# A change to a kernel

A Trainium2 kernel in raw Bass. Each change is traced through the code before it is run; then its result is given, and at the end why.

## The inputs

From the reference program:

~~~python
D_MODEL = 1024
BATCH = 1
SEQ = 256
DEPTH = 2
CHUNK = 64
Q_BLOCK = 128
PLE_DIM = 256
MLA_HEADS = 16
MLA_Q_LORA = D_MODEL // 2
MLA_KV_LORA = D_MODEL // 4
MLA_NOPE = 128
MLA_ROPE = 64
MLA_V = 128
ROPE_THETA = 10000.0
GLA_HEADS = 4
GLA_QK = D_MODEL // 2
GLA_VD = D_MODEL
GLA_DK = GLA_QK // GLA_HEADS
GLA_DV = GLA_VD // GLA_HEADS
GLA_GATE_RANK = 16
GLA_TAU = 16.0
D_FF = 2816
CONV_W = 3
N_MLA = (DEPTH + 1) // 2
N_GLA = DEPTH // 2
DN_ALPHA = (2 * DEPTH) ** 0.25
DN_BETA = (8 * DEPTH) ** -0.25
EPS = 1e-5
NEG_INF = -1e30
N_META = 16
N_A = DEPTH // 2
N_B = DEPTH - N_A
N_HEADS = 8
HEAD_DIM = D_MODEL // N_HEADS
CONV_WIDTH = 3
BLOCK = 128
PAD = (-N_META) % BLOCK
LN_EPS = 1e-5
DEEPNORM_ALPHA = (2 * DEPTH) ** 0.25
DEEPNORM_BETA = (8 * DEPTH) ** -0.25
NEG_INF_2 = -1e30
_drawn_inputs = setup_inputs
def setup_inputs(seed=0):
    out = dict(first_inputs(seed))
    for name, value in second_inputs(seed + 1).items():
        if name != "x":
            out[name + "_2"] = value
    return out
def setup_inputs(seed=0):
    import zlib
    import numpy as np
    out = dict(_drawn_inputs(seed))
    spreads = {}
    factors = {'mla_q_norm': 8.0,
     'mla_kv_norm': 8.0,
     'mla_w_uk': 2.784,
     'gla_b_a': 5.992,
     'gla_o_norm': 33.534,
     'ln1_g': 3.667,
     'ln1_b': 3.928,
     'ln2_g': 3.893,
     'ln2_b': 3.982,
     'ffn_conv_b': 8.0,
     'ple_b_gate': 54.844,
     'f_bias_2': 60.552}
    for name, (base, spread) in spreads.items():
        noise = np.random.default_rng([zlib.crc32(name.encode()), seed]).standard_normal(out[name].shape)
        drawn = base * np.exp(spread * noise) if base else spread * noise
        out[name] = __import__('jax').numpy.asarray(drawn.astype(out[name].dtype))
    for name, factor in factors.items():
        out[name] = (out[name] * factor).astype(out[name].dtype)
    return out
~~~

## The kernel

This version passes the check below. Parts that the changes do not touch are left out, as marked.

~~~python
from contextlib import ExitStack
import numpy as np
import concourse.bass as bass
from concourse import mybir
F32 = mybir.dt.float32
F32R = mybir.dt.float32r
I32 = mybir.dt.int32
ALU = mybir.AluOpType
ACT = mybir.ActivationFunctionType
AX_X = mybir.AxisListType.X
P = 128
D = 1024
KD = D // P
SEQ = 256
META = 16
T = META + SEQ
TOK = slice(META, T)
# ... lines 18 to 20 left out
BANKS = 4
SLOTS = 7
AHEAD = 4
CHUNK = 64
ALPHA = 4 ** 0.25
EPS = 1e-5
NEG = -1e30
# ... lines 28 to 33 left out
PHASES = [("mla_in", 7)]
# ... lines 35 to 42 left out
BASE = {}
UNITS = 0
for _name, _n in PHASES:
    BASE[_name] = UNITS
    UNITS += _n
LN = {"mla": 0, "ffn0": 1, "gla": 2, "ffn1": 3, "ffn2": 4, "conv": 5, "ffn3": 6, "ffn4": 7, "att": 8, "ffn5": 9}
# ... lines 49 to 57 left out
CONV_FFNS = (0, 1)
# ... lines 59 to 68 left out
CCOL = {}
# ... lines 70 to 73 left out
def token_blocks(cw):
    if cw.start:
        return [(META, P), (META + P, P)]
    return [(0, 96), (88, 96), (176, 96)]
def ffn_cols(f):
    return slice(0, T) if f in (2, 3) else TOK
def build(nc, stream, xT, metaT, pT, pos, params, consts, causal, wa2, out):
    ctx = ExitStack()
    with ctx:
        def sb(name, shape, dt=F32):
            return ctx.enter_context(nc.sbuf_tensor(name, shape, dt))
        def sem(name):
            return ctx.enter_context(nc.semaphore(name))
# ... lines 87 to 102 left out
        acc1 = sb("acc1", [P, T])
        acc2 = sb("acc2", [P, T])
        par = sb("par", [P, NPAR])
        con = sb("con", [P, NCON])
        ones = sb("ones", [P, P])
# ... lines 108 to 111 left out
        ps = ctx.enter_context(nc.psum_tensor("ps", [P, 8, 512], F32))
# ... lines 113 to 119 left out
        ident = con[:, CCOL["ident"]:CCOL["ident"] + P]
# ... lines 121 to 127 left out
        sq = view(work, 6016, KD, T)
# ... lines 129 to 132 left out
        c_sq = view(work, 0, 6, SEQ)
# ... lines 134 to 183 left out
        row_mean = cols[:, 20:23]
        row_var = cols[:, 24:27]
# ... lines 186 to 190 left out
        unit_done = sem("unit_done")
        in_x, in_meta, in_pos, in_par, in_con, in_p, in_causal, in_wa2, out_done = (
            sem(n) for n in ("in_x", "in_meta", "in_pos", "in_par", "in_con", "in_p", "in_causal", "in_wa2", "out_done"))
# ... lines 194 to 200 left out
        dve_step = sem("dve_step")
        pool_step = sem("pool_step")
        y_ready = sem("y_ready")
        sq_ready = sem("sq_ready")
        sums_ready = sem("sums_ready")
        stats_ready = sem("stats_ready")
        mean_ready = sem("mean_ready")
        rstd_ready = sem("rstd_ready")
        mean_spread = sem("mean_spread")
        rstd_spread = sem("rstd_spread")
# ... lines 211 to 213 left out
        normed = sem("normed")
        x_ready = sem("x_ready")
        rope_arg = sem("rope_arg")
        rope_tab = sem("rope_tab")
# ... lines 218 to 223 stand in the diff
        c_spread = sem("c_spread_rstd")
# ... lines 225 to 249 left out
        pp_copied = sem("pp_copied")
# ... lines 251 to 292 left out
        cq_ready = sem("cq_ready")
# ... lines 294 to 299 stand in the diff
            for i in range(n):
                body(base + i, (base + i) % BANKS, i, i // 2, i % BANKS)
        block = ctx.enter_context(nc.Block())
        @block.sync
        def _(sp):
# ... lines 305 to 307 left out
            sp.dma_start(x[:, :, TOK], xT.rearrange("(k p) t -> p k t", p=P)).then_inc(in_x, 16)
            for u in range(SLOTS):
                load(u)
            for u in range(SLOTS, UNITS):
                sp.wait_ge(unit_done, u - SLOTS + 1)
                load(u)
            for n in range(KD):
                sp.wait_ge(x_ready, 9 * (KD - 2) + n + 1)
                sp.dma_start(out[n * P:(n + 1) * P, :], x[:, n, TOK]).then_inc(out_done, 16)
            sp.wait_ge(out_done, 16 * KD)
        @block.scalar
        def _(act):
# ... lines 320 to 323 left out
            def hi_next(u):
                hi(u + AHEAD)
            steps = [0]
            def link(ins):
                steps[0] += 1
                ins.then_inc(act_step, 1)
                act.wait_ge(act_step, steps[0])
            def squares(k, tiles, cols):
                for n in tiles:
                    act.wait_ge(y_ready, KD * k + n + 1)
                    nc.scalar.activation(sq[:, n, cols], y[:, n, cols], ACT.Square).then_inc(sq_ready, 1)
            cell = [0]
            def spare(func):
                at = cell[0]
                cell[0] += 1
# ... lines 339 to 352 stand in the diff
                        nc.scalar.activation(a_hi[:, n, cw], y[:, n, cw], ACT.Identity, scale=pcol("ln_g", KD * k + n),
                                             bias=pcol("ln_b", KD * k + n)).then_inc(x_hi_ready, 1)
            def exponentials(a, w0, w1, sm):
                at = 4 * (a % 2)
                act.wait_ge(maxed, a + 1)
                for b, part in ((0, slice(0, w0)), (1, slice(w0, w0 + w1))):
                    nc.scalar.activation(sm[:, a % 2, part], sm[:, a % 2, part], ACT.Exp,
                                         bias=cols[:, at + b:at + b + 1],
                                         accum_out=cols[:, at + 2 + b:at + 3 + b]).then_inc(exped, 1)
# ... lines 362 to 375 left out
            def ffn(f):
# ... lines 377 to 379 left out
                def up(u, slot, i, j, r):
                    jb = r // 2
                    if conv:
                        act.wait_ge(unit_done, u + 1)
                        tap, done = ((f_tg, gate_tap), (f_tu, up_tap))[r % 2]
                        nc.scalar.activation(tap[:, jb, 0:n_cols], ps[:, slot, 0:n_cols], ACT.Identity,
                                             scale=par[:, bass.ds(COL["conv_w"] + (3 * f + 2) * 2 * NF + i, 1)],
                                             bias=par[:, bass.ds(COL["conv_b"] + f * 2 * NF + i, 1)]).then_inc(done, 1)
# ... lines 388 to 392 left out
                    else:
                        hi_next(u)
                        if r % 2 == 0:
                            act.wait_ge(unit_done, u + 1)
                            nc.scalar.activation(f_act[:, jb, 0:n_cols], ps[:, slot, 0:n_cols], ACT.Silu).then_inc(gated, 1)
# ... lines 398 to 401 left out
                def down(u, slot, i, j, r):
# ... lines 403 to 423 stand in the diff
                    act.wait_ge(unit_done, u + n + 1)
                    nc.scalar.activation(f_act[:, n % 2, 0:SEQ], ps[:, slot, 0:SEQ], ACT.Sigmoid,
# ... lines 426 to 436 left out
            def plain(phase, k, cw, per=1):
# ... lines 438 to 446 stand in the diff
            act.dma_start(con[:, :], consts).then_inc(in_con, 16)
# ... lines 448 to 459 left out
            act.wait_ge(rope_arg, 1)
# ... lines 461 to 466 stand in the diff
                if n < 6:
                    nc.scalar.activation(c_raw[:, n, :], ps[:, (u + n) % BANKS, 0:SEQ], ACT.Copy).then_inc(c_copied, 1)
# ... lines 469 to 481 stand in the diff
                    if what == "v":
                        for t in range(2):
                            exponentials(8 * half + t, 128, 256, sm_m)
                    for i in range(n):
                        u = BASE[f"{phase}{half}"] + i
                        slot = u % BANKS
# ... lines 488 to 491 left out
                        elif what == "qr":
                            nc.scalar.activation(qr_raw[:, 2 * i:2 * i + 2, :].rearrange("p a b -> p (a b)"),
                                                 ps[:, slot, :], ACT.Copy).then_inc(qr_copied, 1)
                        elif what == "kn":
                            for b, bank in enumerate((slot, 6 + i)):
                                nc.scalar.activation(
                                    kn[:, 4 * i + 2 * b:4 * i + 2 * b + 2, :].rearrange("p a b -> p (a b)"),
                                    ps[:, bank, :], ACT.Copy).then_inc(k_copied, 1)
                        else:
                            for m, bank in enumerate((slot, 6 + i)):
                                nc.scalar.activation(vm[:, m, 512 * i:512 * i + 512], ps[:, bank, :],
# ... lines 503 to 514 stand in the diff
            u = BASE["gla_a"]
            act.wait_ge(unit_done, u + 1)
            nc.scalar.activation(g_aT[0:32, :], ps[0:32, u % BANKS, 0:SEQ], ACT.Identity,
# ... lines 518 to 570 left out
            for b in range(2):
# ... lines 572 to 578 left out
                nc.scalar.activation(g_var[:, two, :], g_var[:, two, :], ACT.Sqrt).then_inc(go_std, 1)
# ... lines 580 to 583 left out
            layer_norm(LN["gla"], TOK)
# ... lines 585 to 591 stand in the diff
            layer_norm(LN["ffn2"], slice(0, T))
            for i in range(24):
                u, n = BASE["conv_in"] + i, i // 3
                act.wait_ge(unit_done, u + 1)
                if i % 3 == 0:
                    nc.scalar.activation(f_tg[:, n % 2, :], ps[:, u % BANKS, 0:T], ACT.Copy).then_inc(cg_copied, 1)
# ... lines 598 to 605 left out
            for n in range(8):
                u = BASE["kv_k"] + n
                act.wait_ge(unit_done, u + 1)
                nc.scalar.activation(k_sh[:, n, :], ps[:, u % BANKS, 0:T], ACT.Copy).then_inc(ks_copied, 1)
# ... lines 610 to 635 left out
            for i in range(-2, 9):
# ... lines 637 to 648 left out
                if i + 5 < 8:
# ... lines 650 to 658 stand in the diff
            ffn(5)
            layer_norm(LN["ffn5"], TOK)
        @block.gpsimd
        def _(pool):
            steps = [0]
            def sums(k, tiles, cw):
                for n in range(1, tiles):
                    pool.wait_ge(y_ready, KD * k + n + 1)
                    pool.wait_ge(sq_ready, KD * k + n + 1)
                    last = n == tiles - 1
                    for acc, src in ((acc1, y), (acc2, sq)):
                        first = src[:, 0, cw] if n == 1 else acc[:, cw]
                        ins = nc.gpsimd.tensor_tensor(acc[:, cw], first, src[:, n, cw], ALU.add)
                        ins.then_inc(sums_ready if last else pool_step, 1)
# ... lines 673 to 678 stand in the diff
                    for t in range(8):
# ... lines 680 to 686 stand in the diff
                if u < UNITS:
# ... lines 688 to 690 left out
            def lo_next(u):
                lo(u + AHEAD)
            steps = [0]
            def link(*ins):
                steps[0] += 1
                ins[-1].then_inc(dve_step, 1)
                dve.wait_ge(dve_step, steps[0])
            def residual(k, n, bank, cw):
                nc.vector.scalar_tensor_tensor(y[:, n, cw], x[:, n, cw], ALPHA, ps[:, bank, 0:cw.stop - cw.start],
                                               ALU.mult, ALU.add).then_inc(y_ready, 1)
            def layer_norm(k, cw, split):
                n_cols = cw.stop - cw.start
                blocks, rows = len(token_blocks(cw)), token_blocks(cw)[0][1]
                mean, spread = row_mean[0:rows, 0:blocks], row_var[0:rows, 0:blocks]
                dve.wait_ge(stats_ready, k + 1)
                nc.vector.tensor_scalar(mean, ps[0:rows, 6, 0:blocks], 1.0 / D, None, ALU.mult).then_inc(mean_ready, 1)
                dve.wait_ge(mean_ready, k + 1)
                link(nc.vector.tensor_tensor(spread, mean, mean, ALU.mult))
                link(nc.vector.scalar_tensor_tensor(spread, ps[0:rows, 6, 4:4 + blocks], 1.0 / D, spread, ALU.mult, ALU.subtract))
                nc.vector.tensor_scalar(spread, spread, 0.0, EPS, ALU.max, ALU.add).then_inc(var_ready, 1)
                def less_mean(n):
# ... lines 712 to 740 stand in the diff
                a = first + t
                at, bank = 4 * (a % 2), 4 + a % 2
# ... lines 743 to 776 left out
            def ffn(f):
# ... lines 778 to 814 left out
                def down(u, slot, i, j, r):
# ... lines 816 to 826 left out
                if conv:
                    split_p(f)
# ... lines 829 to 841 stand in the diff
                nc.vector.tensor_tensor(mask_c[:, t, 144:416], ps[:, 4 + t % 4, 0:T], mask_a[:, 144:416], ALU.add).then_inc(mask_ready, 1)
            def embedding(l):
                lo_next(BASE[f"proj{l}"] + 1)
                dve.wait_ge(pp_copied, 4 * (l + 1))
                u = BASE[f"gate{l}"]
                for n in range(KD):
                    dve.wait_ge(sig_ready, KD * l + n + 1)
                    link(nc.vector.tensor_tensor(f_act[:, n % 2, 0:SEQ], f_act[:, n % 2, 0:SEQ], pp[:, n, :], ALU.mult))
                    nc.vector.tensor_tensor(x[:, n, TOK], x[:, n, TOK], f_act[:, n % 2, 0:SEQ], ALU.add).then_inc(px_ready, 1)
# ... lines 851 to 868 left out
            def plain(phase, k, cw, per=1):
                n_units = dict(PHASES)[phase]
                early = 3 if per == 1 else 0
                for i in range(early):
                    lo_next(BASE[phase] + i)
# ... lines 874 to 883 stand in the diff
            nc.vector.memset(krm.rearrange("p a b -> p (a b)"), 0.0).then_inc(zeroed, 1)
# ... lines 885 to 912 left out
            dve.wait_ge(meta_split, 1)
# ... lines 914 to 920 stand in the diff
            nc.vector.tensor_scalar(row_c[:, 2:4], ps[:, 6, 2:4], 1.0 / 256, EPS, ALU.mult, ALU.add).then_inc(c_var, 1)
# ... lines 922 to 924 left out
            for n in range(7):
# ... lines 926 to 929 left out
                if n > 0:
# ... lines 931 to 936 stand in the diff
            nc.vector.tensor_tensor(kr_raw, kr_raw, cosT, ALU.mult)
            link(nc.vector.tensor_tensor(qr_t[:, 0, :], ps[:, 7, 0:SEQ], sinT, ALU.mult))
            dve.wait_ge(zeroed, 3)
            nc.vector.tensor_tensor(krm[0:64, 0, :], kr_raw[0:64, :], qr_t[0:64, 0, :], ALU.add).then_inc(kr_ready, 1)
            nc.vector.tensor_tensor(krm[64:P, 1, :], kr_raw[64:P, :], qr_t[64:P, 0, :], ALU.add).then_inc(kr_ready, 1)
            for half in range(2):
# ... lines 943 to 946 left out
                for i in range(2):
                    dve.wait_ge(qr_swapped, 2 * half + i + 1)
                    for n in (2 * i, 2 * i + 1):
                        at = (n % 2) * SEQ
                        nc.vector.tensor_tensor(qr_t[:, n, :], ps[:, 4 + i, at:at + SEQ], sinT, ALU.mult)
                        link(nc.vector.tensor_tensor(qr[:, n, :], qr_raw[:, n, :], cosT, ALU.mult))
                        nc.vector.tensor_tensor(qr[:, n, :], qr[:, n, :], qr_t[:, n, :], ALU.add).then_inc(qr_ready, 1)
# ... lines 954 to 957 left out
                for i in range(2):
                    lo_next(BASE[f"mla_v{half}"] + i)
                attention(8 * half, 8, H_SPLIT["mla"] + 8 * half, 8 * half, 128, 256, sm_m, mask_m, True)
# ... lines 961 to 967 stand in the diff
                lo_next(BASE["gla_a"] + i)
# ... lines 969 to 1024 left out
                    nc.vector.tensor_tensor(h_lo[:, n, TOK], g_h[:, n % 2, :], h_hi[:, n, TOK].bitcast(F32),
                                            ALU.subtract).then_inc(h_split, 1)
# ... lines 1027 to 1033 stand in the diff
            layer_norm(LN["ffn2"], slice(0, T), "ln4")
            for n in range(8):
# ... lines 1036 to 1048 left out
                nc.vector.tensor_tensor(f_h[:, nb, :], ps[:, (u + 2) % BANKS, 0:T], f_tu[:, nb, :], ALU.mult).then_inc(hc_ready, 1)
# ... lines 1050 to 1088 left out
            u = BASE["att_o"]
            for i in range(4):
                dve.wait_ge(unit_done, u + 2 * (i // 2) + 2)
                nc.vector.scalar_tensor_tensor(y[:, i, TOK], x[:, i, TOK], ALPHA, ps[:, i // 2, (i % 2) * SEQ:(i % 2 + 1) * SEQ],
# ... lines 1093 to 1101 stand in the diff
        @block.tensor
        def _(pe):
            def three(dst, wh, wl, xh, xl, first, last):
                nc.tensor.matmul(dst, wh, xh, start=first, stop=False, skip_group_check=True)
# ... lines 1106 to 1109 left out
            def keep_busy(n, bank=5):
                for _ in range(n):
                    nc.tensor.matmul(ps[:, bank, 0:P], ones[:, :], ones[:, :], start=True, stop=True, skip_group_check=True)
# ... lines 1113 to 1120 left out
            def opening(phase, cw, src_hi, src_lo, split, count, n_units):
                base = BASE[phase]
                pe.wait_ge(w_lo_ready, base + n_units)
                for k in range(KD):
                    pe.wait_ge(split, count + k + 1)
                    for u in range(base, base + n_units):
                        ins = three(ps[:, u % BANKS, 0:cw.stop - cw.start], *tile(u, k), src_hi[:, k, cw],
                                    src_lo[:, k, cw], k == 0, k == KD - 1)
                        if k == KD - 1:
                            ins.then_inc(unit_done, 1)
# ... lines 1131 to 1166 stand in the diff
                    pe.wait_ge(mask_ready, t - 3)
                nc.tensor.matmul(ps[:, 4 + t % 4, 0:T], ident[0:8, t:t + 1].to_broadcast([8, P]), neg_c[0:8, :],
                                 start=True, stop=True, skip_group_check=True).then_inc(q_spread, 1)
# ... lines 1170 to 1175 left out
            def ffn(f, src_hi, src_lo, x_stage):
# ... lines 1177 to 1189 left out
                for half in range(2):
                    bank = 4 * (1 - half)
                    def down(u, slot, i, j, r):
# ... lines 1193 to 1204 left out
                    for kk in range(2):
                        for q in range(4):
# ... lines 1207 to 1213 stand in the diff
                    pe.wait_ge(h_split, base + NF)
                    for q in range(4):
                        for v in range(closing):
                            for kk in range(2):
                                k = NF - 2 * (closing - v) + kk
                                ins = three(ps[:, bank + q, 0:n_cols], *tile(u + v, 4 * kk + q), h_hi[:, k, cw],
                                            h_lo[:, k, cw], False, v == closing - 1 and kk == 1)
                            if q == 3:
# ... lines 1222 to 1246 stand in the diff
                    pe.wait_ge(turned_sb, a + 1)
# ... lines 1248 to 1250 left out
                    nc.tensor.matmul(ps[:, a % 2, 0:SEQ], v0, pt[:, a % 2, 0:SEQ], start=True, stop=False,
                                     skip_group_check=True)
                    ins = nc.tensor.matmul(ps[:, a % 2, P:SEQ], v1, pt[:, a % 2, SEQ:384], start=False, stop=True,
                                           skip_group_check=True)
# ... lines 1255 to 1269 left out
                mix(n_heads - 1)
# ... lines 1271 to 1282 stand in the diff
            nc.tensor.matmul(ps[:, 7, 0:SEQ], swap, kr_raw, start=True, stop=True).then_inc(kr_swapped, 1)
            keep_busy(2)
# ... lines 1285 to 1290 left out
            for half in range(2):
                pe.wait_ge(c_split, 4)
                if half:
                    pe.wait_ge(h_split, H_SPLIT["mla"] + 8)
# ... lines 1295 to 1326 left out
                def mla_scores(t, bank):
                    for b, at, width in ((0, 0, P), (1, P, SEQ)):
# ... lines 1329 to 1332 left out
                        ins = nc.tensor.matmul(dst, qr[:, t // 2, block_q], krm[:, t % 2, 0:width], start=False, stop=True,
                                               skip_group_check=True)
# ... lines 1335 to 1340 left out
                for i in range(2):
                    u = BASE[f"mla_v{half}"] + i
                    pe.wait_ge(w_lo_ready, u + 1)
                    for m in range(2):
                        tokens = slice(META + m * P, META + (m + 1) * P)
# ... lines 1346 to 1354 left out
            pe.wait_ge(h_split, H_SPLIT["ffn0"])
# ... lines 1356 to 1372 stand in the diff
            pe.wait_ge(x_split, X_SPLIT["ln2"])
            whole(TOK, b_hi, b_lo)(BASE["gla_a"], BASE["gla_a"] % BANKS, 0, 0, 0)
            def by_token(phase, i, first_bank):
                u = BASE[phase] + i
                slot = u % BANKS
                pe.wait_ge(w_lo_ready, u + 1)
                for kk in range(2):
                    k = 2 * (i % 4) + kk
                    for m in range(2):
                        tokens = slice(META + m * P, META + (m + 1) * P)
# ... lines 1383 to 1416 left out
            for n in range(8):
# ... lines 1418 to 1429 left out
                else:
# ... lines 1431 to 1433 left out
                    for t in range(8):
                        ins = nc.tensor.matmul(ps[:, 6 + c % 2, t * CHUNK:(t + 1) * CHUNK],
                                               g_S[:, t // 2, (t % 2) * P:(t % 2 + 1) * P],
                                               g_q[:, t // 2, CHUNK * c:CHUNK * (c + 1)], start=True, stop=True,
                                               skip_group_check=True)
# ... lines 1439 to 1443 left out
            for b in range(2):
                for bank, src in ((4 + b, g_o), (6 + b, g_osq)):
                    for hd in (0, 1):
                        for v in range(2):
                            ins = nc.tensor.matmul(ps[:, bank, hd * 256:(hd + 1) * 256], ones[:, :],
                                                   src[:, 4 * b + 2 * hd + v, :], start=v == 0, stop=v == 1,
                                                   skip_group_check=True)
                ins.then_inc(go_sums, 1)
# ... lines 1452 to 1470 stand in the diff
                if n >= 2:
                    pe.wait_ge(vs_copied, 2 * (n - 1))
                for at, first, rows in ((0, 0, META), (P, META, P), (2 * P, META + P, P)):
# ... lines 1474 to 1482 left out
            whole(slice(0, T), a_hi, a_lo)(u, u % BANKS, 0, 0, 0)
# ... lines 1484 to 1490 stand in the diff
                pe.wait_ge(x_split, X_SPLIT["ln7"] + k + 1)
# ... lines 1492 to 1534 left out
            def att_out(t):
# ... lines 1536 to 1539 left out
                for n in range(4):
                    at = (n % 2) * SEQ
# ... lines 1542 to 1558 left out
            pe.wait_ge(h_split, H_SPLIT["ffn5"])
            for n in range(4, 8):
                pe.wait_ge(w_lo_ready, u_o + n + 1)
# ... lines 1562 to 1570 stand in the diff
def _units(tiles):
# ... lines 1572 to 1583 left out
    for half in (slice(0, 8), slice(8, 16)):
# ... lines 1585 to 1656 left out
    first = np.where(np.arange(META + P)[None, :] <= META + q, 0.0, NEG)
    second = np.where(np.arange(T)[None, :] <= META + P + q, 0.0, NEG)
# ... lines 1659 to 1685 left out
~~~

## The check

Each version is built for the chip and then run in the instruction-level simulator with its race detector on. The run must end, and the outputs must be finite and agree with the reference within bounds. A version can fail by a data race, a semaphore race, a deadlock, NaN or inf, wrong values, a read of memory that it has not written, or a refusal by the build. The simulator fills memory that was never written with NaN and refuses most reads of bytes that still belong to an earlier tile.

## Change 1, to the kernel above

~~~diff
--- before.py
+++ after.py
@@ -218,6 +218,7 @@
         mla_mask = sem("mla_mask")
         c_copied = sem("c_copied")
         c_sums = sem("c_sums")
+        c_pooled = sem("c_pooled")
         c_var = sem("c_var")
         c_std = sem("c_std")
         c_rstd = sem("c_rstd")
@@ -294,6 +295,7 @@
         cq_copied = sem("cq_copied")
         aq_copied = sem("aq_copied")
         cols_of = {name: slice(0, T) if name in ("ffn2", "conv", "ffn3") else TOK for name in LN}
+        pooled_of = {name: 8 if name in ("ffn0", "ffn1") else 7 for name in LN}
         def each_unit(phase, body, n=None, first=0):
             n = n or dict(PHASES)[phase]
             base = BASE[phase] + first
@@ -339,14 +341,15 @@
                 nc.scalar.activation(idle[0:1, at:at + 1], ones1[0:1, 0:1], func)
             def warm(func):
                 spare(func)
-            def layer_norm(k, cw):
+            def layer_norm(k, cw, after=None):
                 blocks, rows = len(token_blocks(cw)), token_blocks(cw)[0][1]
-                warm(ACT.Sqrt)
                 act.wait_ge(var_ready, k + 1)
                 nc.scalar.activation(row_var[0:rows, 0:blocks], row_var[0:rows, 0:blocks], ACT.Sqrt).then_inc(std_ready, 1)
+                if after is not None:
+                    hi_next(after)
                 for n in range(KD):
                     act.wait_ge(normed, KD * k + n + 1)
-                    if k == 9 or n >= 2:
+                    if k == 9 or n >= 1:
                         nc.scalar.activation(x[:, n, cw], y[:, n, cw], ACT.Identity, scale=pcol("ln_g", KD * k + n),
                                              bias=pcol("ln_b", KD * k + n)).then_inc(x_ready, 1)
                     if k < 9:
@@ -403,21 +406,28 @@
                     hi_next(u)
                 warm(ACT.Gelu_apprx_tanh if conv else ACT.Silu)
                 each_unit(f"up{f}", up)
+                warm(ACT.Sqrt)
                 if conv:
                     split_p(f)
-                for half in range(2):
-                    last = BASE[f"down{f}"] + 11 * half + 10
-                    each_unit(f"down{f}", down, 10, 11 * half)
-                    squares(LN[f"ffn{f}"], range(4 * half, 4 * half + 4), cw)
+                k = LN[f"ffn{f}"]
+                last = BASE[f"down{f}"] + 21
+                each_unit(f"down{f}", down, 10)
+                squares(k, range(4), cw)
+                hi_next(BASE[f"down{f}"] + 10)
+                each_unit(f"down{f}", down, 10, 11)
+                if conv:
                     hi_next(last)
+                squares(k, (4, 5), cw)
+                hi_next(last + 1 if conv else last)
+                squares(k, (6, 7), cw)
             def projected(l, i):
                 u = BASE[f"proj{l}"] + i
                 act.wait_ge(unit_done, u + 1)
                 for b in range(2):
                     two = pp[:, 4 * i + 2 * b:4 * i + 2 * b + 2, :].rearrange("p a b -> p (a b)")
                     nc.scalar.activation(two, ps[:, 4 + b, :], ACT.Copy).then_inc(pp_copied, 1)
-                hi_next(u)
             def embedding(l):
+                warm(ACT.Sigmoid)
                 u = BASE[f"gate{l}"]
                 for n in range(KD):
                     slot = (u + n) % BANKS
@@ -438,9 +448,12 @@
                 early = 3 if per == 1 else 0
                 for i in range(early):
                     hi_next(BASE[phase] + i)
-                for i in range(dict(PHASES)[phase]):
-                    if i >= early:
+                last = dict(PHASES)[phase] - 1
+                for i in range(last + 1):
+                    if early <= i < last or i == last and per > 1:
                         hi_next(BASE[phase] + i)
+                    if i == last - 1 and per == 1:
+                        hi_next(BASE[phase] + last)
                     if i % per == per - 1:
                         squares(k, [i // per], cw)
             act.dma_start(par[:, :], params).then_inc(in_par, 16)
@@ -461,6 +474,7 @@
             nc.scalar.activation(sinT, sinT, ACT.Sin).then_inc(rope_tab, 1)
             nc.scalar.activation(cosT, cosT, ACT.Sin).then_inc(rope_tab, 1)
             act.wait_ge(zeroed, 2)
+            warm(ACT.Sqrt)
             u = BASE["mla_in"]
             for n in range(7):
                 act.wait_ge(unit_done, u + n + 1)
@@ -469,13 +483,14 @@
                     nc.scalar.activation(c_sq[:, n, :], ps[:, (u + n) % BANKS, 0:SEQ], ACT.Square).then_inc(c_copied, 1)
                 else:
                     nc.scalar.activation(kr_raw, ps[:, (u + n) % BANKS, 0:SEQ], ACT.Copy).then_inc(c_copied, 1)
-                hi_next(u + n)
-            warm(ACT.Sqrt)
+                if n < 6:
+                    hi_next(u + n)
             act.wait_ge(c_var, 2)
             nc.scalar.activation(row_c, row_c, ACT.Sqrt).then_inc(c_std, 1)
             for n in range(6):
                 act.wait_ge(c_normed, n + 1)
                 nc.scalar.activation(b_hi[:, n, TOK], c_raw[:, n, :], ACT.Copy).then_inc(c_hi, 1)
+            hi_next(u + 6)
             for half in range(2):
                 warm(ACT.Exp)
                 for phase, n, what in (("mla_qn", 4, "qn"), ("mla_qr", 2, "qr"), ("mla_kn", 2, "kn"), ("mla_v", 2, "v")):
@@ -503,12 +518,13 @@
                                                      ACT.Copy).then_inc(v_copied, 1)
                         hi_next(u)
                 attention(8 * half, 8, 8 * half, 128, 256, sm_m, pt_m)
+            warm(ACT.Sqrt)
             plain("mla_o", LN["mla"], TOK, 2)
             layer_norm(LN["mla"], TOK)
             load_p(0)
             ffn(0)
             projected(0, 0)
-            layer_norm(LN["ffn0"], TOK)
+            layer_norm(LN["ffn0"], TOK, BASE["proj0"] + 1)
             projected(0, 1)
             embedding(0)
             act.dma_start(g_wa2[0:32, :], wa2).then_inc(in_wa2, 16)
@@ -585,7 +601,7 @@
             load_p(1)
             ffn(1)
             projected(1, 0)
-            layer_norm(LN["ffn1"], TOK)
+            layer_norm(LN["ffn1"], TOK, BASE["proj1"] + 1)
             projected(1, 1)
             embedding(1)
             ffn(2)
@@ -650,9 +666,13 @@
                     query(i + 5)
                 if 3 <= i < 6:
                     hi_next(BASE["att_o"] + i - 3)
+            warm(ACT.Sqrt)
             squares(LN["att"], range(4), TOK)
             for i in range(3, 8):
-                hi_next(BASE["att_o"] + i)
+                if i < 7:
+                    hi_next(BASE["att_o"] + i)
+                if i == 6:
+                    hi_next(BASE["att_o"] + 7)
                 if i >= 4:
                     squares(LN["att"], [i], TOK)
             layer_norm(LN["att"], TOK)
@@ -673,6 +693,15 @@
                     if not last:
                         steps[0] += 2
                         pool.wait_ge(pool_step, steps[0])
+            for acc, first, last in ((acc1, 0, 4), (acc2, 4, 6)):
+                for n in range(first + 1, last):
+                    pool.wait_ge(c_copied, 2 * n + 2)
+                    before = c_sq[:, first, :] if n == first + 1 else acc[:, TOK]
+                    ins = nc.gpsimd.tensor_tensor(acc[:, TOK], before, c_sq[:, n, :], ALU.add)
+                    ins.then_inc(c_pooled if n == last - 1 else pool_step, 1)
+                    if n < last - 1:
+                        steps[0] += 1
+                        pool.wait_ge(pool_step, steps[0])
             for name, k in LN.items():
                 if name == "gla":
                     pool.wait_ge(go_sq, 2)
@@ -680,7 +709,7 @@
                         if t % 4 == 0:
                             pool.wait_ge(go_mean, t // 2 + 1)
                         nc.gpsimd.tensor_tensor(g_o[:, t, :], g_o[:, t, :], g_mu[:, t // 2, :], ALU.subtract).then_inc(go_sub, 1)
-                sums(k, 6, cols_of[name])
+                sums(k, pooled_of[name], cols_of[name])
         @block.vector
         def _(dve):
             def lo(u):
@@ -712,29 +741,30 @@
                     steps[0] += 1
                     nc.vector.tensor_tensor(y[:, n, cw], y[:, n, cw], ps[:, 7, 0:n_cols], ALU.subtract).then_inc(dve_step, 1)
                     return steps[0]
+                dve.wait_ge(mean_spread, k + 1)
+                lessened = [less_mean(0)]
                 dve.wait_ge(std_ready, k + 1)
                 nc.vector.reciprocal(spread, spread).then_inc(rstd_ready, 1)
-                dve.wait_ge(mean_spread, k + 1)
-                lessened = [less_mean(0), less_mean(1)]
+                lessened += [less_mean(1), less_mean(2)]
                 dve.wait_ge(rstd_spread, k + 1)
-                made = [0, 0]
+                made = 0
                 for n in range(KD + 1):
                     if n < KD:
                         dve.wait_ge(dve_step, lessened[n])
                         nc.vector.tensor_tensor(y[:, n, cw], y[:, n, cw], ps[:, 6, 0:n_cols], ALU.mult).then_inc(normed, 1)
-                    if n < 2 and k < 9:
+                    if n == 0 and k < 9:
                         dve.wait_ge(normed, KD * k + n + 1)
                         steps[0] += 1
-                        made[n] = steps[0]
+                        made = steps[0]
                         nc.vector.tensor_scalar(x[:, n, cw], y[:, n, cw], pcol("ln_g", KD * k + n), pcol("ln_b", KD * k + n),
                                                 ALU.mult, ALU.add).then_inc(dve_step, 1)
-                    if n + 2 < KD:
-                        lessened.append(less_mean(n + 2))
+                    if n + 3 < KD:
+                        lessened.append(less_mean(n + 3))
                     if n >= 1 and k < 9:
                         m = n - 1
                         dve.wait_ge(x_hi_ready, X_SPLIT[split] + m + 1)
-                        if m < 2:
-                            dve.wait_ge(dve_step, made[m])
+                        if m == 0:
+                            dve.wait_ge(dve_step, made)
                         nc.vector.tensor_tensor(a_lo[:, m, cw], x[:, m, cw], a_hi[:, m, cw].bitcast(F32),
                                                 ALU.subtract).then_inc(x_split, 1)
             def masked(t, first, w0, w1, sm, mask, mla):
@@ -829,13 +859,18 @@
                 for half in range(2):
                     last = BASE[f"down{f}"] + 11 * half + 10
                     each_unit(f"down{f}", down, 10, 11 * half)
+                    if half and conv:
+                        lo_next(last)
                     for n in range(4):
                         if n < 3:
                             dve.wait_ge(down_tile, 6 * f + 3 * half + n + 1)
                         else:
+                            if half:
+                                lo_next(last + 1 if conv else last)
                             dve.wait_ge(unit_done, last + 1)
                         residual(LN[f"ffn{f}"], 4 * half + n, 4 * (1 - half) + n, cw)
-                    lo_next(last)
+                    if half == 0:
+                        lo_next(last)
             def head_mask(t):
                 dve.wait_ge(q_spread, t + 1)
                 nc.vector.tensor_tensor(mask_c[:, t, 0:144], ps[:, 4 + t % 4, 0:144], mask_a[:, 0:144], ALU.add)
@@ -874,10 +909,14 @@
                 for i in range(n_units):
                     u = BASE[phase] + i
                     if i % per == per - 1:
+                        ahead = i >= 5
+                        for back in reversed(range(per)):
+                            if ahead:
+                                lo_next(u - back)
                         dve.wait_ge(unit_done, u + 1)
                         residual(k, i // per, (u - per + 1) % BANKS, cw)
                         for back in reversed(range(per)):
-                            if i - back >= early:
+                            if i - back >= early and not ahead:
                                 lo_next(u - back)
             nc.vector.memset(ones[:, :], 1.0).then_inc(zeroed, 1)
             nc.vector.memset(ones1[:, :], 1.0).then_inc(zeroed, 1)
@@ -914,7 +953,7 @@
             nc.vector.tensor_tensor(b_lo[:, :, 0:META], x[:, :, 0:META], b_hi[:, :, 0:META].bitcast(F32),
                                     ALU.subtract).then_inc(meta_lo, 1)
             u = BASE["mla_in"]
-            for n in range(7):
+            for n in range(6):
                 lo_next(u + n)
             dve.wait_ge(c_sums, 1)
             nc.vector.tensor_scalar(row_c[:, 0:2], ps[:, 6, 0:2], 1.0 / 512, EPS, ALU.mult, ALU.add).then_inc(c_var, 1)
@@ -931,6 +970,7 @@
                     dve.wait_ge(c_hi, n)
                     nc.vector.tensor_tensor(b_lo[:, n - 1, TOK], c_raw[:, n - 1, :], b_hi[:, n - 1, TOK].bitcast(F32),
                                             ALU.subtract).then_inc(c_split, 1)
+            lo_next(BASE["mla_in"] + 6)
             dve.wait_ge(kr_swapped, 1)
             dve.wait_ge(c_copied, 13)
             dve.wait_ge(c_split, 6)
@@ -961,7 +1001,6 @@
             plain("mla_o", LN["mla"], TOK, 2)
             layer_norm(LN["mla"], TOK, "ln0")
             ffn(0)
-            lo_next(BASE["proj0"])
             layer_norm(LN["ffn0"], TOK, "ln1")
             embedding(0)
             for i in range(5):
@@ -1027,7 +1066,6 @@
             plain("gla_o", LN["gla"], TOK)
             layer_norm(LN["gla"], TOK, "ln2")
             ffn(1)
-            lo_next(BASE["proj1"])
             layer_norm(LN["ffn1"], TOK, "ln3")
             embedding(1)
             ffn(2)
@@ -1093,9 +1131,12 @@
                                                ALU.mult, ALU.add).then_inc(y_ready, 1)
             lo_next(u + 3)
             for i in range(4, 8):
+                if i == 7:
+                    lo_next(u + i)
                 dve.wait_ge(unit_done, u + i + 1)
                 residual(LN["att"], i, ATT_O_BANK[i], TOK)
-                lo_next(u + i)
+                if i < 7:
+                    lo_next(u + i)
             layer_norm(LN["att"], TOK, "ln8")
             ffn(5)
             layer_norm(LN["ffn5"], TOK, None)
@@ -1131,36 +1172,40 @@
             def stream_product(phase, cw, src_hi, src_lo, x_stage, n_units=3):
                 opening(phase, cw, src_hi, src_lo, x_split, X_SPLIT[x_stage], n_units)
                 each_unit(phase, whole(cw, src_hi, src_lo), dict(PHASES)[phase] - n_units, n_units)
-            def stats(k, cw, pooled, busy=6):
+            def sums(k, cw, pooled):
                 blocks = token_blocks(cw)
                 rows = blocks[0][1]
+                def column(at_col, src, first=False, last=False):
+                    for j, (at, _) in enumerate(blocks):
+                        ins = nc.tensor.matmul(ps[0:rows, 6, at_col + j:at_col + j + 1], src[:, at:at + rows], ones[:, 0:1],
+                                               start=first and j == 0, stop=last, skip_group_check=True)
+                    return ins
+                pe.wait_ge(sums_ready, 2 * k + 1)
+                ins = column(0, acc1, True, pooled == KD)
+                for n in range(pooled, KD):
+                    pe.wait_ge(y_ready, KD * k + n + 1)
+                    column(0, y[:, n, :], False, n == KD - 1)
                 pe.wait_ge(sums_ready, 2 * k + 2)
-                for col, acc in ((0, acc1), (4, acc2)):
-                    for j, (at, _) in enumerate(blocks):
-                        nc.tensor.matmul(ps[0:rows, 6, col + j:col + j + 1], acc[:, at:at + rows], ones[:, 0:1],
-                                         start=col == 0 and j == 0, stop=False, skip_group_check=True)
+                ins = column(4, acc2, False, pooled == KD)
                 for n in range(pooled, KD):
-                    for col, src, ready in ((0, y, y_ready), (4, sq, sq_ready)):
-                        pe.wait_ge(ready, KD * k + n + 1)
-                        for j, (at, _) in enumerate(blocks):
-                            ins = nc.tensor.matmul(ps[0:rows, 6, col + j:col + j + 1], src[:, n, at:at + rows], ones[:, 0:1],
-                                                   start=False, stop=n == KD - 1, skip_group_check=True)
+                    pe.wait_ge(sq_ready, KD * k + n + 1)
+                    ins = column(4, sq[:, n, :], False, n == KD - 1)
                 ins.then_inc(stats_ready, 1)
-                if busy:
-                    keep_busy(1)
-                def spread(bank, row, ready, done):
-                    pe.wait_ge(ready, k + 1)
-                    for j, (at, _) in enumerate(blocks):
-                        ins = nc.tensor.matmul(ps[:, bank, at - cw.start:at - cw.start + rows],
-                                               row[0:rows, j:j + 1].to_broadcast([rows, P]), ident[0:rows, 0:rows],
-                                               start=True, stop=True, skip_group_check=True)
-                    ins.then_inc(done, 1)
-                spread(7, row_mean, mean_ready, mean_spread)
-                if busy:
-                    keep_busy(3)
-                spread(6, row_var, rstd_ready, rstd_spread)
-                if busy:
-                    keep_busy(busy)
+            def spread(k, cw, bank, row, ready, done):
+                blocks = token_blocks(cw)
+                rows = blocks[0][1]
+                pe.wait_ge(ready, k + 1)
+                for j, (at, _) in enumerate(blocks):
+                    ins = nc.tensor.matmul(ps[:, bank, at - cw.start:at - cw.start + rows],
+                                           row[0:rows, j:j + 1].to_broadcast([rows, P]), ident[0:rows, 0:rows],
+                                           start=True, stop=True, skip_group_check=True)
+                ins.then_inc(done, 1)
+            def stats(k, cw):
+                sums(k, cw, 7)
+                spread(k, cw, 7, row_mean, mean_ready, mean_spread)
+                keep_busy(3)
+                spread(k, cw, 6, row_var, rstd_ready, rstd_spread)
+                keep_busy(6)
             def spread_c(t):
                 pe.wait_ge(c_ready, 1)
                 if t >= 4:
@@ -1207,7 +1252,7 @@
                             ins = three(ps[:, bank + q, 0:n_cols], *tile(u, 4 * kk + q), h_hi[:, kk, cw],
                                         h_lo[:, kk, cw], kk == 0, False)
                     ins.then_inc(unit_done, 1)
-                    closing = (1, 3)[half]
+                    closing = (1, 2 if f in CONV_FFNS else 3)[half]
                     each_unit(f"down{f}", down, 10 - closing, 11 * half + 1)
                     u += 11 - closing
                     pe.wait_ge(w_lo_ready, u + closing)
@@ -1222,25 +1267,25 @@
                                 ins.then_inc(unit_done, 1)
                         if q < 3:
                             ins.then_inc(down_tile, 1)
-            def project(l, i):
+            def project(l, i, quarters):
                 u = BASE[f"proj{l}"] + i
-                slot = u % BANKS
                 pe.wait_ge(w_lo_ready, u + 1)
                 pe.wait_ge(p_split, 2 * (l + 1))
                 if i:
-                    pe.wait_ge(pp_copied, 4 * l + 2)
-                for q in range(4):
+                    pe.wait_ge(pp_copied, 4 * l + 1 + quarters[0] // 2)
+                for q in quarters:
                     dst = ps[:, 4 + q // 2, (q % 2) * SEQ:(q % 2 + 1) * SEQ]
                     for k in range(2):
                         ins = three(dst, *tile(u, 2 * q + k), b_hi[:, k, TOK], b_lo[:, k, TOK], k == 0, k == 1)
-                ins.then_inc(unit_done, 1)
+                if q == 3:
+                    ins.then_inc(unit_done, 1)
             def wide(phase, cw, k, h_count):
                 opening(phase, cw, h_hi, h_lo, h_split, h_count - KD, 4)
                 for i in range(4, 8):
                     u = BASE[phase] + i
                     pe.wait_ge(y_ready, KD * k + i - 3)
                     whole(cw, h_hi, h_lo)(u, u % BANKS, i, i // 2, i % BANKS)
-                stats(k, cw, 6)
+                stats(k, cw)
             def attention(first, n_heads, h_base, scores_of, pt, p_of, value):
                 def mix(t):
                     a = first + t
@@ -1271,12 +1316,11 @@
             pe.wait_ge(zeroed, 1)
             keep_busy(20)
             stream_product("mla_in", TOK, a_hi, a_lo, "init", 1)
-            for n in range(6):
-                at = 0 if n < 4 else 2
-                pe.wait_ge(c_copied, 2 * n + 2)
-                for b in range(2):
-                    ins = nc.tensor.matmul(ps[:, 6, at + b:at + b + 1], c_sq[:, n, b * P:(b + 1) * P], ones[:, 0:1],
-                                           start=n == 0 and b == 0, stop=n in (3, 5), skip_group_check=True)
+            for at, acc in ((0, acc1), (2, acc2)):
+                pe.wait_ge(c_pooled, at // 2 + 1)
+                for b, (tokens, _) in enumerate(token_blocks(TOK)):
+                    ins = nc.tensor.matmul(ps[:, 6, at + b:at + b + 1], acc[:, tokens:tokens + P], ones[:, 0:1],
+                                           start=at == 0 and b == 0, stop=True, skip_group_check=True)
             ins.then_inc(c_sums, 1)
             pe.wait_ge(c_copied, 13)
             pe.wait_ge(in_con, 16)
@@ -1356,17 +1400,21 @@
             def mla_o(u, slot, i, j, r):
                 second = r % 2
                 pe.wait_ge(w_lo_ready, u + 1)
+                if second == 0 and j >= 2:
+                    pe.wait_ge(y_ready, KD * LN["mla"] + j - 1)
                 for k in range(8):
                     ins = three(ps[:, (slot - second) % BANKS, 0:SEQ], *tile(u, k), h_hi[:, 8 * second + k, TOK],
                                 h_lo[:, 8 * second + k, TOK], second == 0 and k == 0, second == 1 and k == 7)
                 ins.then_inc(unit_done, 1)
             each_unit("mla_o", mla_o)
-            stats(LN["mla"], TOK, 6)
+            stats(LN["mla"], TOK)
             ffn(0, a_hi, a_lo, "ln0")
-            project(0, 0)
-            stats(LN["ffn0"], TOK, 6, 0)
-            project(0, 1)
-            keep_busy(12, (BASE["gate0"] + 3) % BANKS)
+            project(0, 0, (0, 1, 2, 3))
+            sums(LN["ffn0"], TOK, 8)
+            project(0, 1, (0, 1))
+            spread(LN["ffn0"], TOK, 7, row_mean, mean_ready, mean_spread)
+            spread(LN["ffn0"], TOK, 6, row_var, rstd_ready, rstd_spread)
+            project(0, 1, (2, 3))
             stream_product("gate0", TOK, a_hi, a_lo, "ln1")
             pe.wait_ge(pp_copied, 4)
             keep_busy(12)
@@ -1452,19 +1500,21 @@
             keep_busy(24, (BASE["gla_o"] + 3) % BANKS)
             wide("gla_o", TOK, LN["gla"], H_SPLIT["ffn1"])
             ffn(1, a_hi, a_lo, "ln2")
-            project(1, 0)
-            stats(LN["ffn1"], TOK, 6, 0)
-            project(1, 1)
-            keep_busy(12, (BASE["gate1"] + 3) % BANKS)
+            project(1, 0, (0, 1, 2, 3))
+            sums(LN["ffn1"], TOK, 8)
+            project(1, 1, (0, 1))
+            spread(LN["ffn1"], TOK, 7, row_mean, mean_ready, mean_spread)
+            spread(LN["ffn1"], TOK, 6, row_var, rstd_ready, rstd_spread)
+            project(1, 1, (2, 3))
             stream_product("gate1", TOK, a_hi, a_lo, "ln3")
             pe.wait_ge(meta_lo, 1)
             ffn(2, b_hi, b_lo, "ple1")
-            stats(LN["ffn2"], slice(0, T), 6)
+            stats(LN["ffn2"], slice(0, T))
             stream_product("conv_in", slice(0, T), a_hi, a_lo, "ln4")
             keep_busy(9)
             wide("conv_out", slice(0, T), LN["conv"], H_SPLIT["ffn3"])
             ffn(3, a_hi, a_lo, "ln5")
-            stats(LN["ffn3"], slice(0, T), 6)
+            stats(LN["ffn3"], slice(0, T))
             stream_product("kv_k", slice(0, T), a_hi, a_lo, "ln6")
             def turn_values(n):
                 pe.wait_ge(vT_copied, n + 1)
@@ -1484,7 +1534,7 @@
             turn_values(7)
             pe.wait_ge(vs_copied, 16)
             ffn(4, a_hi, a_lo, "ln6")
-            stats(LN["ffn4"], TOK, 6)
+            stats(LN["ffn4"], TOK)
             u_q, u_o = BASE["att_q"], BASE["att_o"]
             pe.wait_ge(w_lo_ready, u_q + 3)
             for k in range(KD):
@@ -1562,9 +1612,9 @@
                 for k in range(KD):
                     ins = three(ps[:, ATT_O_BANK[n], 0:SEQ], *tile(u_o + n, k), h_hi[:, k, TOK], h_lo[:, k, TOK], k == 0, k == KD - 1)
                 ins.then_inc(unit_done, 1)
-            stats(LN["att"], TOK, 6)
+            stats(LN["att"], TOK)
             ffn(5, a_hi, a_lo, "ln8")
-            stats(LN["ffn5"], TOK, 6, 0)
+            stats(LN["ffn5"], TOK)
 def _tiles(w):
     k, n = w.shape
     return w.reshape(k // P, P, n // P, P).transpose(2, 0, 1, 3)
~~~

### Trace

1. Hunks in order.
 - Semaphore `c_pooled`; dict `pooled_of` (8 for ffn0/ffn1, else 7).
 - Scalar `layer_norm`: `warm(ACT.Sqrt)` removed, `after` added, x written by Scalar for n >= 1 instead of n >= 2.
 - Scalar `ffn`: warm moved; the down loop unrolled, `hi_next` moved. `projected` loses `hi_next(u)`; `embedding` warms Sigmoid.
 - Scalar `plain`, `mla_in`, `att_o`: `hi_next` moved.
 - Pool: new c_sq sums into acc1/acc2; `sums` tile count 7 or 8.
 - Vector `layer_norm`: subtraction before the reciprocal, three tiles ahead, one x tile on Vector.
 - Vector `ffn`, `plain`, `mla_in`, `att_o`: `lo_next` moved; `lo_next(BASE["proj0"])` and its twin removed.
 - Tensor: `stats` split into `sums`/`spread`; `closing` 2 for conv; `project` by quarters; c sums from acc1/acc2; `mla_o` waits on `y_ready`.

2. Do the `hi` splits stay in unit order? `hi_next(u)` calls `hi(u + AHEAD)`, so the arguments must run consecutively.
 - Conv ffn, Scalar, with B = BASE["down0"]: the `up`/`split_p` part is partly unseen. The down body gives B..B+9, then `hi_next(B+10)`, B+11..B+20, `hi_next(last)` with last = B+21, and `hi_next(last + 1)` = B+22.
 - B+22 is proj0 unit 0 if the phase order is down then proj; the list is left out. That call replaces the one in `projected(0, 0)`.
 - `layer_norm(..., BASE["proj0"] + 1)` gives the next, replacing the one in `projected(0, 1)`.
 - Non-conv: B+10, then B+21 between the tile pairs. Each index appears once.

3. Vector `lo` in a conv ffn: half 0 gives B+10 at its end. Half 1 gives B+21 directly after the body, then `lo_next(last + 1)` = proj unit 0 at n = 3. The removed `lo_next(BASE["proj0"])` is that same index. `embedding` still opens with `lo_next(BASE["proj0"] + 1)`. The order holds.

4. Can the early splits deadlock? `hi(u+4)` and `lo(u+4)` write split storage, whose guard lies in the omitted lines 688 to 690; it presumably waits for release of unit u, which is `unit_done`.
 - Conv: `closing` is now 2, so `each_unit(down, 10 - 2 = 8, 12)` runs units B+12..B+19 and the closing block covers B+20 and B+21. `u += 11 - closing` gives B+20, and `pe.wait_ge(w_lo_ready, u + closing)` needs B+22.
 - In the closing block k = NF - 2*(2 - v) + kk, so v=0 takes NF-4, NF-3 and v=1 takes NF-2, NF-1: contiguous after eight units plus the first.
 - `if q == 3` increments `unit_done` per v: B+20 after its final q=3 product, then B+21. The scalar call `hi_next(B+20)` in the body needs B+21 done at most if the guard is for that unit.
 - With Scalar's `hi_next(last)` before squares (4, 5): unit B+21 finishes on the tensor queue after all q, independently of y. Tensor needs `w_lo_ready` B+22, already made by splits called for B+17. No cycle.
 - The next one, `hi_next(last + 1)`, needs proj unit 0 done at most, if the guard is for that unit. `project(0,0)` waits `w_lo_ready` proj0+1 (made four earlier) and `p_split`, and writes banks 4 and 5. Down half 1 uses bank = 4*(1-1) = 0, so banks 0-3; half 0 used 4-7. Banks 4 and 5 are free of half 1, and half 0's residual precedes in Vector order.

5. Does tensor `project(0,0)` know that half 0's residuals have read banks 4 and 5? The down closures for half 1 need h and run long after, but a semaphore is needed. Line 1193 to 1204 are left out. `p_split` is issued by Vector in `split_p(f)`, before down, so it does not cover this. But the earlier code ran `project(0, 0)` at the same place with the same waits, and `lo_next(B+10)` on Vector follows half 0's residuals; `w_lo_ready` for later units is incremented by Vector after them. Tensor's wait on B+22 implies the half-0 residuals were issued ahead of it, in a strict FIFO. This ordering is unchanged by the change.

6. Proj second unit: `project(0, 1, (0, 1))` waits `pp_copied >= 4l + 1 + 0`, bank 4 copied by b = 0. `(2, 3)` waits 4l + 2, bank 5. `unit_done` rises only when q == 3. Correct.
 - Between them stand `spread(7)` and `spread(6)`. Scalar order: `projected(0,0)`, `layer_norm`, `projected(0,1)`. Scalar's `layer_norm` waits `var_ready`, then `hi_next(proj0 + 1)`.

7. Deadlock question: does `hi_next(after)`, `hi(proj0+5)`, wait for `unit_done` of proj0+1, which Tensor gives only after `spread(..., rstd_ready, ...)`?
 - `std_ready` is incremented by the Sqrt before `hi_next(after)`. Vector: mean, `var_ready`, `mean_spread`, `less_mean(0)`, `std_ready`, reciprocal, `rstd_ready`. Tensor then passes both spreads, and `project(2, 3)` needs only `pp_copied`. So `unit_done` for proj0+1 comes without Scalar progress. No cycle.
 - Vector's `lo_next(proj0+1)` stays after `layer_norm`, in `embedding`.

8. Tensor `sums` with pooled = 8: `column(0, acc1, True, True)`: start on j == 0 of the first call, which clears the bits of bank 6 in the written quadrants. For j=1, start False with the bit clear overwrites. Column 4 then likewise overwrites. For 96 rows in the T case the quadrants are the same.
 - `sums_ready` meaning: Pool increments it at acc1's last add, then at acc2's, inside the n loop. `sums_ready >= 2k+1` is acc1's and 2k+2 acc2's: is the increment order sure? Each Pool core runs in sequence and the instruction completes when all eight signal, so acc1's completion precedes acc2's on the one queue; both are by the same engine. Same-partition operands keep the cores independent.
 - However, the race detector could see `sums_ready` >= 2k+1 as met by either increment; one engine's FIFO increments it, so the first is acc1's.
 - `steps[0] += 2` only when not last; `pool_step` from the new c loop adds steps consistently: acc1 range gives n=1,2 on `pool_step` (2) and n=3 on `c_pooled`; acc2 first=4, last=6, n=5 only, on `c_pooled`. `steps` = 2, matching.

9. acc1 at the c sums: Pool waits `c_copied >= 2n+2`: n=1 needs 4, covering tiles 0 and 1 (two per tile, Scalar FIFO). Writes go to `acc[:, TOK]`, columns 16..272. Tensor reads `acc[:, tokens:tokens+P]` with tokens 16 and 144. Match. Column `at+b` of bank 6: start once, then overwrite with clear bits.
 - Is acc1 overwritten in the first LN before Tensor reads it? `sums(mla)` waits `y_ready`, which follows attention, long after `c_sums`.
 - `c_sq` is `view(work, 0, 6, SEQ)`; its overwrite by attention buffers follows normalisation, which waits on `c_sums` (Vector `dve.wait_ge(c_sums, 1)`). That implies Pool's reads.
 - Bank 6 versus `opening` of mla_in: banks 0-3.

10. Does acc2's reuse across LNs stay ordered? Pool's next `sums` waits `y_ready` of LN k+1, which follows `stats_ready` k. With pooled = 7, the last tile n=7 is fed from y and sq directly. `y[:, n, :]` with `at` absolute: right. Vector's `less_mean` writes y only after `mean_spread`, which follows the sums.

11. Bank 6 in Vector's `layer_norm`: `spread(7)` writes bank 7 while Vector computes variance from bank 6; different banks. `keep_busy(3)` uses bank 5. `spread(6)` follows `rstd_ready`, after the variance reads.
 - In the new order for ffn0, `project(0, 1, (0, 1))` writes bank 4, and Vector reads bank 6. No collision. Removed `keep_busy` in bank gate0+3 carried no wait.
 - `less_mean(0)` now precedes the reciprocal; `mean_spread` needs `mean_ready`, not `rstd_ready`. Tensor gives it first. No cycle.

12. Same-bank collision: `sums` for column 0 can now run while anything reads bank 6? Vector's mean read waits `stats_ready`. For LN conv ffn0, bank 6 was last read by half 0's residual n=2, ordered per step 5. For mla_o, bank 6 last held attention data, and `sums_ready` 2k+1 implies y tiles 0..6, after attention.
 - For `wide` and `ffn5` the y waits are stronger than before.

13. Vector loop indices: `lessened` has 3 entries, then at trip n appends n+3: n=0 gives 3, n=4 gives 7. `lessened[n]` at n=7 exists. `less_mean(n)` writes y[:, n]; bank 7 read. `made` is used when m == 0. Scalar writes x for n >= 1, `x_ready` per LN is now 7 for k < 9.
 - `sp.wait_ge(x_ready, 9 * (KD - 2) + n + 1)` still counts 9*6 = 54, while the nine earlier norms now contribute 9*7 = 63.

14. Who increments `x_ready`? Printed: only Scalar, `if k == 9 or n >= 1: ... .then_inc(x_ready, 1)`. Before: n >= 2, six per LN, 54 before LN 9, so the sync wait matched exactly. Now 63 precede LN 9.
 - Sync waits for 55 at n=0. That value is reached at LN 7 (LN 0..6 give 49; the sixth increment of LN 7 makes 55). For n=7 the wait is 62, reached in LN 8.
 - So `out[n*P:...] <- x[:, n, TOK]` would be issued after LN 7 or 8, before LN 9 writes x. The sync queue first finishes loads up to UNITS-1, each waiting `unit_done >= u - 6`, so the last load waits for UNITS - 7 units, in ffn5's down phase. By then LN 8 is over and 63 is reached, so all output DMAs go out while ffn5's down phase is still running.
 - LN 9's Scalar writes of x[:, n, TOK] then have no ordering against those DMA reads: `out_done` is waited only by sync. The data is also stale: x after LN 8, not the final.

15. Could the diff alter that sync line elsewhere? No hunk touches it; it is printed as context outside hunks with `KD - 2`. LN order values 0..9 and KD=8 are printed. Other x_ready waits may be left out. The fault stands on printed lines: a DMA read of x against later writes of x that nothing orders (Scalar's activation in `k == 9`), a race, with stale values as the consequence. The detector reports the race while running, before outputs are compared.

16. Weighing. The split order, bank use and pooled sums all closed. The sync wait `9 * (KD - 2) + n + 1` is certain to be met seven norms' worth too early, so output DMAs read x unordered with the last norm's writes. Forecast: the race detector is expected to report it as a data race on x; wrong values would follow, a semaphore complaint being less likely since Scalar alone increments in FIFO.

Verdict before the run: it fails with a data race (chance of passing: 4 in 100).

### Result

The version failed with a data race.

~~~text
RaceCondition: Single-core race (core 0)
WRITE(x) without proper synchronization with prior op READ(x) that updates out_done to 16, but this WRITE only waited on out_done >= 0. The prior op is SDMA packets on HWDGE queue of SP (qSPDynamicHW) engines 0,1,2,3,4,5,6,7,8,9,10,11,12,13,14,15 (#558 on engine 0).
Prior Instruction I-1163 :  SP DMACopy wait:S[x_ready]>=55 out=[dt.float32@out_set:[[256, 128], [1, 256]]] in=[dt.float32@x_set+16:[[2176, 128], [1, 256]]] queue=qSPDynamicHW mode=Copy oob_is_err=True cce_op=AluOpType.bypass single_packet=False ant_dge_precooked=True  update:S[out_done]+=16
Current Instruction I-3986 : ACT Activation wait:S[normed]>=73 out=[dt.float32@x_set+16:[[2176, 128], [1, 256]]] in=[dt.float32@y_set+16:[[2176, 128], [1, 256]], dt.float32@par_set+166:[[567, 128], [1, 1]], dt.float32@par_set+86:[[567, 128], [1, 1]], 0] func=ActivationFunctionType.Identity  update:S[x_ready]++1
~~~

## Trying a fix

Step 14 found this: the DMA's x_ready>=55 is 9 * (KD - 2) + 1, while the Activation with normed>=73 is tile 0 of norm 9. Nine norms now give 63 increments, so the printed output wait must count KD - 1 per norm.

~~~diff
--- before.py
+++ after.py
@@ -315,5 +315,5 @@
                 load(u)
             for n in range(KD):
-                sp.wait_ge(x_ready, 9 * (KD - 2) + n + 1)
+                sp.wait_ge(x_ready, 9 * (KD - 1) + n + 1)
                 sp.dma_start(out[n * P:(n + 1) * P, :], x[:, n, TOK]).then_inc(out_done, 16)
             sp.wait_ge(out_done, 16 * KD)
~~~

The waits become 64 to 71. Norm 9 adds eight increments to 63, so each output DMA follows the final write of its own tile, and the last count is reachable. The failing run had already come to norm 9 without an earlier report, which speaks for the other reordered waits. What remains is an x_ready wait or increment in left-out lines, or wrong values that the race hid; both look unlikely. Chance of passing: 91 in 100.

The patched version passed the check.

The run confirms the cause and the cure: with waits of 64 to 71 the race is gone, the outputs agree and no second fault appears. It was not run on a chip. The patch adds no order beyond what each output copy needs and gives up nothing of the change. Restricting the `x_ready` increment to `n >= 2` for `k < 9` would have met the old constant instead. The pass covers the hunks together, and proves none alone.

## Why change 1 failed

The rule comes from the arithmetic of the code: a wait for at least a count stands for a producer only if the increments that can come without that producer fall short of the count. Before the change six increments per norm gave 54, which `9 * (KD - 2)` matched, so each wait was met by norm 9's own tile.

A chip can be harmed too: by the code, nothing keeps the copies of x to `out` behind the final norm's writes, so they can carry old values (not run).

The trace in hindsight. The forecast was right, by the real cause. Steps 13 and 14 decided it, and their counts hold. That all the output copies go out while ffn5's down phase is still running, as step 14 says, is likely timing; no wait makes it certain, and the race does not need it.

Step 16 is false in "seven norms' worth too early": the constant is 63 − 54 = 9 increments short, one for each earlier norm. Step 4 is false in placing the guards of both `hi` and `lo` in lines 688 to 690: those lines stand inside Vector's `lo`, and the body of Scalar's `hi` is in other left-out lines.

The message settles the doubt of step 15 about the wait itself: it ran with the printed count. Steps 2, 4 and 5 leaned on unseen lines (the phase order, the guards inside `hi` and `lo`, the start of `down`). The patched version passes with those parts as they stand, which supports their closing in the simulator only.

To carry over. When a change alters how many times a counting semaphore is incremented, for instance by moving work between engines, recount every wait on that semaphore, including those on another engine that no hunk touches.
